# FFN operand feeding: pre-split sums for products 5 and 6 stored for ten of the eleven pairs, pacing by real split work, and rescheduled sums

A Trainium2 kernel in Tile, reviewed for correctness before it was run.

## The reference

~~~python
import math
import jax, jax.numpy as jnp
from jax import lax
import numpy as np
D_MODEL = 1024
BATCH = 1
SEQ = 1024
DEPTH = 1
PLE_DIM = 256
D_FF = 2816
EPS = 1e-6
GLA_HEADS = 4
GLA_DK = 128
GLA_DV = 256
GLA_LOWRANK = 16
GLA_TAU = 16.0
GLA_CHUNK = 64
DSA_HEADS = 8
DSA_LATENT = 128
IDX_HEADS = 8
IDX_DIM = 64
TOPK_MAX = 256
Q_BLOCK = 128
REL_BUCKETS = 32
REL_MAX_DIST = 128
IN_SIZES = (
    GLA_HEADS * GLA_DK,
    GLA_HEADS * GLA_DK,
    GLA_HEADS * GLA_DV,
    GLA_HEADS * GLA_DV,
    GLA_LOWRANK,
    DSA_HEADS * DSA_LATENT,
    DSA_LATENT,
    IDX_HEADS * IDX_DIM,
    IDX_DIM,
    IDX_HEADS,
    2 * D_MODEL,
)
D_IN = sum(IN_SIZES)
kernel_name = "gla_dsa_parallel_hybrid_macaron"
def rms_norm(x, g):
    xf = x.astype(jnp.float32)
    y = xf * lax.rsqrt(jnp.mean(xf * xf, axis=-1, keepdims=True) + EPS)
    return (y * g.astype(jnp.float32)).astype(x.dtype)
def swiglu(x, w_in, w_out):
    gate, up = jnp.split(x @ w_in, 2, axis=-1)
    return (jax.nn.silu(gate) * up) @ w_out
def t5_bucket(dist):
    max_exact = REL_BUCKETS // 2
    d = jnp.maximum(dist, 0)
    ratio = jnp.maximum(d, 1).astype(jnp.float32) / max_exact
    large = max_exact + (jnp.log(ratio) / math.log(REL_MAX_DIST / max_exact)
                         * (REL_BUCKETS - max_exact)).astype(jnp.int32)
    large = jnp.minimum(large, REL_BUCKETS - 1)
    return jnp.where(d < max_exact, d, large)
def gla_chunked(q, k, v, log_a):
    B, H, S, dk = q.shape
    dv = v.shape[-1]
    C = GLA_CHUNK
    N = S // C
    def to_chunks(t):
        return jnp.moveaxis(t.reshape(B, H, N, C, t.shape[-1]), 2, 0)
    causal = jnp.tril(jnp.ones((C, C), dtype=bool))[:, :, None]
    def step(state, inp):
        qi, ki, vi, gi = inp
        b = jnp.cumsum(gi.astype(jnp.float32), axis=2)
        o_inter = jnp.einsum('bhtd,bhde->bhte', qi * jnp.exp(b), state)
        diff = b[:, :, :, None, :] - b[:, :, None, :, :]
        decay = jnp.exp(jnp.where(causal, diff, -jnp.inf))
        scores = jnp.einsum('bhtd,bhsd,bhtsd->bhts', qi, ki, decay)
        o_intra = jnp.einsum('bhts,bhse->bhte', scores, vi)
        b_last = b[:, :, -1:, :]
        k_dec = ki * jnp.exp(b_last - b)
        new_state = (jnp.exp(b_last[:, :, 0, :])[..., None] * state
                     + jnp.einsum('bhsd,bhse->bhde', k_dec, vi))
        return new_state, o_inter + o_intra
    state0 = jnp.zeros((B, H, dk, dv), jnp.float32)
    _, out = lax.scan(step, state0, (to_chunks(q), to_chunks(k), to_chunks(v), to_chunks(log_a)))
    return jnp.moveaxis(out, 0, 2).reshape(B, H, S, dv)
def dsa_attention(q, c_kv, q_idx, k_idx, w_idx, rel_bias):
    B, S, H, dc = q.shape
    top_k = min(TOPK_MAX, S // 4)
    nb = S // Q_BLOCK
    key_pos = jnp.arange(S, dtype=jnp.int32)
    bidx = jnp.arange(B)[:, None, None]
    def blocks(t):
        return jnp.moveaxis(t.reshape(B, nb, Q_BLOCK, *t.shape[2:]), 1, 0)
    def one_block(args):
        blk, qb, qib, wb = args
        q_pos = blk * Q_BLOCK + jnp.arange(Q_BLOCK, dtype=jnp.int32)
        dots = jnp.einsum('bthd,bsd->bths', qib, k_idx).astype(jnp.float32) * (IDX_DIM ** -0.5)
        w = wb.astype(jnp.float32) * (IDX_HEADS ** -0.5)
        score = jnp.einsum('bths,bth->bts', jax.nn.relu(dots), w)
        causal = key_pos[None, :] <= q_pos[:, None]
        score = jnp.where(causal[None], score, -jnp.inf)
        _, sel = lax.top_k(score, top_k)
        valid = sel <= q_pos[None, :, None]
        kv_sel = c_kv[bidx, sel]
        bias = rel_bias[t5_bucket(q_pos[None, :, None] - sel)]
        logits = (jnp.einsum('bthc,btkc->bthk', qb, kv_sel).astype(jnp.float32) * (dc ** -0.5)
                  + jnp.moveaxis(bias, -1, 2).astype(jnp.float32))
        logits = jnp.where(valid[:, :, None, :], logits, -jnp.inf)
        probs = jax.nn.softmax(logits, axis=-1)
        return jnp.einsum('bthk,btkc->bthc', probs.astype(kv_sel.dtype), kv_sel)
    out = lax.map(one_block, (jnp.arange(nb, dtype=jnp.int32), blocks(q), blocks(q_idx), blocks(w_idx)))
    return jnp.moveaxis(out, 0, 1).reshape(B, S, H, dc)
def hybrid_mixer(u, w_in, alpha_w, alpha_b, gla_norm_g, gla_w_out, ckv_g, dsa_w_out, rel_bias, w_out):
    B, S, _ = u.shape
    split_pts = np.cumsum(IN_SIZES)[:-1].tolist()
    (gq, gk, gv, gr, ga, dq, dkv, iq, ik, iw, gates) = jnp.split(u @ w_in, split_pts, axis=-1)
    def heads(t, n):
        return t.reshape(B, S, n, -1).transpose(0, 2, 1, 3)
    log_a = jax.nn.log_sigmoid((ga @ alpha_w + alpha_b).astype(jnp.float32)) / GLA_TAU
    o = gla_chunked(heads(gq, GLA_HEADS) * (GLA_DK ** -0.5), heads(gk, GLA_HEADS),
                    heads(gv, GLA_HEADS), heads(log_a, GLA_HEADS))
    o = rms_norm(o, gla_norm_g.reshape(GLA_HEADS, 1, GLA_DV)).astype(u.dtype)
    o = o.transpose(0, 2, 1, 3).reshape(B, S, GLA_HEADS * GLA_DV) * jax.nn.silu(gr)
    y_gla = o @ gla_w_out
    c_kv = rms_norm(dkv, ckv_g)
    od = dsa_attention(dq.reshape(B, S, DSA_HEADS, DSA_LATENT), c_kv,
                       iq.reshape(B, S, IDX_HEADS, IDX_DIM), ik, iw, rel_bias)
    y_dsa = od.reshape(B, S, DSA_HEADS * DSA_LATENT) @ dsa_w_out
    g_gla, g_dsa = jnp.split(jax.nn.sigmoid(gates), 2, axis=-1)
    return (g_gla * y_gla + g_dsa * y_dsa) @ w_out
def setup_inputs(seed: int = 0) -> dict:
    key = jax.random.key(seed)
    ks = jax.random.split(key, 24)
    L, D, F = DEPTH, D_MODEL, D_FF
    def dense(k, shape, fan_in):
        return jax.random.normal(k, shape, jnp.float32) * (fan_in ** -0.5)
    def gain(k, shape):
        return 1.0 + 0.05 * jax.random.normal(k, shape, jnp.float32)
    return {
        "x": jax.random.normal(ks[0], (BATCH, SEQ, D), jnp.float32),
        "p": jax.random.normal(ks[1], (DEPTH, BATCH, SEQ, PLE_DIM), jnp.float32),
        "ffn1_norm": gain(ks[2], (L, D)),
        "ffn1_w_in": dense(ks[3], (L, D, 2 * F), D),
        "ffn1_w_out": dense(ks[4], (L, F, D), F),
        "mix_norm": gain(ks[5], (L, D)),
        "mix_w_in": dense(ks[6], (L, D, D_IN), D),
        "gla_alpha_w": dense(ks[7], (L, GLA_LOWRANK, GLA_HEADS * GLA_DK), GLA_LOWRANK),
        "gla_alpha_b": 0.1 * jax.random.normal(ks[8], (L, GLA_HEADS * GLA_DK), jnp.float32),
        "gla_out_norm": gain(ks[9], (L, GLA_HEADS * GLA_DV)),
        "gla_w_out": dense(ks[10], (L, GLA_HEADS * GLA_DV, D), GLA_HEADS * GLA_DV),
        "ckv_norm": gain(ks[11], (L, DSA_LATENT)),
        "dsa_w_out": dense(ks[12], (L, DSA_HEADS * DSA_LATENT, D), DSA_HEADS * DSA_LATENT),
        "rel_bias": 0.5 * jax.random.normal(ks[13], (REL_BUCKETS, DSA_HEADS), jnp.float32),
        "mix_w_out": dense(ks[14], (L, D, D), D),
        "ffn2_norm": gain(ks[15], (L, D)),
        "ffn2_w_in": dense(ks[16], (L, D, 2 * F), D),
        "ffn2_w_out": dense(ks[17], (L, F, D), F),
        "ple_norm": gain(ks[18], (L, D)),
        "ple_w_gate": dense(ks[19], (L, D, D), D),
        "ple_w_proj": dense(ks[20], (L, PLE_DIM, D), PLE_DIM),
        "final_norm": gain(ks[21], (D,)),
    }
def reference(x, p, ffn1_norm, ffn1_w_in, ffn1_w_out, mix_norm, mix_w_in, gla_alpha_w, gla_alpha_b,
              gla_out_norm, gla_w_out, ckv_norm, dsa_w_out, rel_bias, mix_w_out, ffn2_norm, ffn2_w_in,
              ffn2_w_out, ple_norm, ple_w_gate, ple_w_proj, final_norm):
    h = x
    for i in range(DEPTH):
        h = h + 0.5 * swiglu(rms_norm(h, ffn1_norm[i]), ffn1_w_in[i], ffn1_w_out[i])
        h = h + hybrid_mixer(rms_norm(h, mix_norm[i]), mix_w_in[i], gla_alpha_w[i], gla_alpha_b[i],
                             gla_out_norm[i], gla_w_out[i], ckv_norm[i], dsa_w_out[i], rel_bias,
                             mix_w_out[i])
        h = h + 0.5 * swiglu(rms_norm(h, ffn2_norm[i]), ffn2_w_in[i], ffn2_w_out[i])
        hn = rms_norm(h, ple_norm[i])
        h = h + jax.nn.sigmoid(hn @ ple_w_gate[i]) * (p[i] @ ple_w_proj[i])
    return rms_norm(h, final_norm)
_drawn_inputs = setup_inputs
def setup_inputs(seed=0):
    import zlib
    import numpy as np
    out = dict(_drawn_inputs(seed))
    spreads = {}
    factors = {'gla_alpha_b': 4.714,
     'gla_out_norm': 11.206,
     'ckv_norm': 8.0,
     'ffn2_norm': 3.299,
     'ple_norm': 55.328}
    for name, (base, spread) in spreads.items():
        noise = np.random.default_rng([zlib.crc32(name.encode()), seed]).standard_normal(out[name].shape)
        drawn = base * np.exp(spread * noise) if base else spread * noise
        out[name] = __import__('jax').numpy.asarray(drawn.astype(out[name].dtype))
    for name, factor in factors.items():
        out[name] = (out[name] * factor).astype(out[name].dtype)
    return out
~~~

## The kernel before

This version passed the check below.

Parts that the change does not touch are left out, as marked.

~~~python
import collections
import math
from contextlib import ExitStack
import numpy as np
import concourse.bass as bass
import concourse.tile as tile
from concourse import mybir
F32 = mybir.dt.float32
FR = mybir.dt.float32r
U8 = mybir.dt.uint8
I32 = mybir.dt.int32
AF = mybir.ActivationFunctionType
ALU = mybir.AluOpType
AX = mybir.AxisListType
NOSYNC = mybir.DependencyInfo(mybir.DependencyClass.NoSync, mybir.DependencyReason.DATA)
PSUM = bass.MemoryType.PSUM
DRAM = bass.MemoryType.DRAM
P = 128
T = 1024
KD = 8
NF = 22
KP = KD // 2
FP = NF // 2
WINDOWS = ((0, 4), (4, 8), (8, 11))
ORDER = (0, 1, 2, 3, 4, 5, 6, 7)
AHEAD = 4
EPS = 1e-6
TOPK_PACE = 7.0
LAT_SHARE = 0.99
H = 4
LEVELS = (1, 2, 4, 8, 16, 32, 64)
AH = 8
SCALE = 128.0 ** -0.5
LOW31 = 2 ** 31 - 1
TINY = 2.0 ** -126
SIGNED = 6
TOPK_ROUND = 5.0
FUTURE = -2.0e38
NEG = -1.0e30
SEVEN = (1, 5, 6, 3, 7, 2, 4)
BLOCKS = ((1, 1), (2, 1), (1, 2), (2, 2)), ((1, 1), (1, 2), (2, 1), (2, 2))
BANK = {1: 0, 6: 0, 7: 0, 4: 0, 5: 1, 3: 1, 2: 2}
G1, GM, G2, GP, GF, GO = (8 * i for i in range(6))
GAB, GCK, NG = 48, 52, 53
MISC, IQ, DKV, GQ, GK, GV, DQ, GR, GT = 0, 1, 5, 6, 10, 14, 22, 30, 38
def F(ap):
    return ap.bitcast(F32)
class Layer:
    def __init__(self, tc, a):
        self.tc, self.nc, self.a = tc, tc.nc, a
        self.pe = None
        self.te, self.ve, self.ac, self.pl = (_InOrder(tc, getattr(tc.nc, e)) for e in ("tensor", "vector", "scalar", "gpsimd"))
    def pool(self, name, bufs=1, side=None, space=None):
        kw = {}
        if space is not None:
            kw["space"] = space
        if space is not DRAM:
            kw["reuse_waits"] = "tile"
        if side is not None:
            kw["side"] = side
        cm = self.tc.tile_pool(name=name, bufs=bufs, **kw)
        return cm
    def unit(self, pool, tag, name, dtype=F32, bufs=None, shape=(P, T)):
        kw = {} if bufs is None else {"bufs": bufs}
        return pool.tile(list(shape), dtype, tag=tag, name=name, **kw)
    def banks(self, **tags):
        if self.pe is not None:
            self.pe.close()
        self.pe = ExitStack()
        self.pp = self.pe.enter_context(self.pool("ps" + "".join(tags), space=PSUM))
        self.tags = tags
        self.turn = {"d": 0, "s": 0}
    def psum(self, shape, dtype, tag=None, name=None):
        if tag in self.tags:
            return self.pp.tile(shape, dtype, tag=tag, name=name, bufs=self.tags[tag])
        more = {"d": "e", "s": "t"}[tag]
        own = {"d": 2, "s": 1}[tag]
        n = own + self.tags.get(more, 0)
        i = self.turn[tag]
        self.turn[tag] = (i + 1) % n
        if i < own:
            return self.pg.tile(shape, dtype, tag=tag, name=name, bufs=own)
        return self.pp.tile(shape, dtype, tag=more, name=name, bufs=self.tags[more])
    def raw(self, src, kt, small=None):
        if small is not None:
            raw = small.tile([P, kt * P], F32, tag="m", name="wr")
        else:
            raw = self.wp.tile([P, kt * P], F32, tag="wr", name="wr", bufs=4)
        self.nc.sync.dma_start(raw, src)
        return raw
    def weight(self, src, kt, small=None, ac=None, eng=None, raw=None):
# ... lines 92 to 94 left out
        if small is not None:
            wh, wl = (small.tile([P, kt * P], FR, tag="m", name=n) for n in ("wh", "wl"))
        else:
            wh, wl = (self.wp.tile([P, kt * P], FR, tag="w", name=n, bufs=5) for n in ("wh", "wl"))
        (ac or nc.scalar).activation(wh, raw, AF.Copy)
        (eng or self.weng).tensor_tensor(wl, raw, F(wh), op=ALU.subtract)
        return wh, wl
    def dense(self, src, kt, xs, w=None, halves=(0, 1), te=None, mid=None, order=None):
        te = te or self.nc.tensor
        wh, wl = w or self.weight(src, kt)
        ps = {h: self.psum([P, 512], F32, tag="d", name="pd") for h in halves}
        for i, k in enumerate(order or range(kt)):
            self.column(te, ps, (wh, wl), k, xs[k], i == 0, i == kt - 1)
            if mid is not None and i == kt - 3:
                next(mid, None)
        return [(slice(h * 512, h * 512 + 512), ps[h]) for h in halves]
    def column(self, te, ps, w, k, x, first, last):
        (wh, wl), (xh, xl) = w, x
        ks = slice(k * P, (k + 1) * P)
        for ww, moving in ((wh, (xh, xl)), (wl, (xh,))):
            for h in ps:
                for v in moving:
                    te.matmul(ps[h], ww[:, ks], v[:, h * 512:h * 512 + 512],
                              start=first and ww is wh and v is xh, stop=last and ww is wl)
    def split(self, src, pool, tag, gain=None, ac=None, eng=None):
        ac, eng = ac or self.nc.scalar, eng or self.nc.vector
        xh = pool.tile([P, T], FR, tag=tag, name="xh")
        xl = pool.tile([P, T], FR, tag=tag, name="xl")
        if gain is None:
            ac.activation(xh, src, AF.Copy)
            eng.tensor_tensor(xl, src, F(xh), op=ALU.subtract)
        else:
            g = self.gains[:, gain:gain + 1]
            ac.activation(xh, src, AF.Copy, scale=g)
            eng.scalar_tensor_tensor(xl, src, g, F(xh), op0=ALU.mult, op1=ALU.subtract)
        return xh, xl
    def rfactor(self, ss, n, out, direct=True, c0=0, c1=8):
        for _ in self.rsteps(ss, n, out, self.nc.tensor, direct, c0, c1):
            pass
    def rsteps(self, ss, n, out, te, direct=True, c0=0, c1=8):
        nc = self.nc
        nb = c1 - c0
        r = self.rp.tile([P, 8], F32, tag="r8", name="r8", bufs=2)[:, :nb]
# ... lines 138 to 155 left out
        rt = self.rp.tile([P, P], F32, tag="rt", name="rt", bufs=1)
        nc.vector.tensor_copy(rt[:nb, :], pt[:nb, :P])
        row = self.dr.tile([nb, P], F32, name="d_r")
# ... lines 159 to 161 left out
    def products(self, a, w, plain):
        jobs = [_Job(a[w + "i"][f], KP, f < plain) for f in range(NF)]
        for wi, (k0, k1) in enumerate(WINDOWS):
            jobs += [_Job(a[f"{w}o{wi}"][n], k1 - k0) for n in range(KP)]
        return jobs
    def start(self, jobs, between=None):
# ... lines 168 to 171 left out
    def load7(self, between=None):
        if self.loaded < len(self.jobs):
            j = self.jobs[self.loaded]
            self.loaded += 1
            for r, row in ((1, (1, 1)), (0, (2, 1))) if between else ((0, (2, 1)), (1, (1, 1))):
                t = self.wp.tile([P, 1024], F32, tag="wr", name="wr", bufs=4)
# ... lines 178 to 183 left out
    def sums7(self, job, step, eng=None):
        if job >= len(self.jobs):
            return
        j = self.jobs[job]
        p, x, y, op = (
            (5, (2, 1), (2, 2), ALU.add), (6, 5, (1, 1), ALU.subtract),
            (3, (1, 2), 6, ALU.subtract), (7, (1, 1), (2, 1), ALU.subtract))[step]
        x, y = (j.blk[v] if isinstance(v, tuple) else j.w[v] for v in (x, y))
        if p != 7:
            j.w[p] = self.wsp.tile([P, 512], F32, tag="ws", name="ws")[:, :j.n]
        (eng or self.pl).tensor_tensor(j.w[p], x, y, op=op)
    def headrest(self, src, n):
        w = self.wp.tile([P, 2, 512], FR, tag="w", name="w", bufs=5)
        self.ac.activation(w[:, 0, :n], src, AF.Copy)
        self.ve.tensor_tensor(w[:, 1, :n], src, F(w[:, 0, :n]), op=ALU.subtract)
        return w
    def split7(self):
        job, q = self.next
        if job < len(self.jobs):
            j = self.jobs[job]
            self.ready.append(self.headrest(j.blk[BLOCKS[job][q]] if j.plain else j.w[SEVEN[q]], j.n))
            self.next = (job, q + 1) if q < (3 if j.plain else 6) else (job + 1, 0)
    def seven(self, job):
        j, ps = self.jobs[job], {}
        for q, p in enumerate(SEVEN):
            at = BANK[p]
            new = at not in ps
            if new:
                ps[at] = self.psum([P, 512], F32, tag="d", name="pd")
            w = self.ready.pop(0)
            for i in range(j.n // P):
                x = j.ops[p][i]
                for ww, half in ((0, 0), (0, 1), (1, 0)):
                    self.te.matmul(ps[at], w[:, ww, i * P:(i + 1) * P], x[:, half * 512:half * 512 + 512],
                                   start=new and i == 0 and ww == 0 and half == 0,
                                   stop=(i + 1) * P == j.n and ww == 1, skip_group_check=True)
            j.done(p, ps[at])
            self.split7()
            step = q - 3 if job == self.plain else q
            if 0 <= step < 4:
                self.sums7(job + 1, step, self.ve if job in self.crowded else None)
            if step == 3:
                self.load7()
            for f in self.todo.pop((job, q), []):
                f()
            yield q
    def later(self, job, q, f):
        self.todo[job + q // 7, q % 7].append(f)
    def head(self, src, pool, tag, gain=None):
        o = pool.tile([P, T], FR, tag=tag, name="xo")
# ... lines 234 to 238 left out
    def rest(self, o, src, gain=None):
        if gain is None:
            self.ve.tensor_tensor(o[:, 512:], src, F(o[:, :512]), op=ALU.subtract)
        else:
            self.ve.scalar_tensor_tensor(o[:, 512:], src, gain, F(o[:, :512]), op0=ALU.mult, op1=ALU.subtract)
    def part(self, src, pool, tag):
        o = self.head(src, pool, tag)
        self.rest(o, src)
        return o
    def ffn(self, x, square, R, rs, gain2, d, keep, pool, hp, xa, follow, beside=None):
        nc = self.nc
        plain = self.plain
        lo, hi = slice(0, 512), slice(512, 1024)
        self.crowded = (NF - 1, NF)
        place = x.place
        def m(name="m"):
            return pool.tile([P, 512], F32, tag="m", name=name)
        if plain:
            self.split7()
            x.tile(0)
            self.split7()
            x.tile(1)
            self.split7()
            self.split7()
            for j in range(2, KD):
                x.tile(j)
# ... lines 265 to 271 left out
            x.scaled()
            x.bare(6)
            self.split7()
            self.split7()
            self.load7()
            for i in range(3):
                self.sums7(plain, i, self.ve)
            x.bare(7)
            x.bare(4)
        ops = [{p: [None] * (k1 - k0) for p in SEVEN} for k0, k1 in WINDOWS]
        H = [None] * KD
        hid, ts, sp = d["hid"], d["ts"], d["sp"]
        def source(p, j):
            t, h = {1: (hid[2 * j], lo), 2: (hid[2 * j + 1], lo), 3: (hid[2 * j + 1], hi), 5: (ts[2 * j], lo),
                    4: (ts[2 * j], hi), 6: (ts[2 * j + 1], lo), 7: (ts[2 * j + 1], hi)}[p]
            return t[:, h]
        def feed(wi):
            k0, k1 = WINDOWS[wi]
            todo = [(p, i) for p in SEVEN for i in range(k1 - k0)]
            n, asked = len(todo), []
            def ask():
                while todo and len(asked) < 6:
                    p, i = todo.pop(0)
                    t = None
                    if wi or p not in (5, 6):
                        t = m("b")
                        nc.sync.dma_start(t, source(p, k0 + i))
                    asked.append((t, p, i))
            ask()
            yield 0
            for c in range(n):
                ask()
                t, p, i = asked.pop(0)
                if t is None:
                    pl, tag = place(p)
                    ops[wi][p][i] = o = pl.tile([P, T], FR, tag=tag, name="xo")
                    nc.sync.dma_start(F(o), sp[2 * i + p - 5])
                else:
                    ops[wi][p][i] = self.part(t, *place(p))
                yield c + 1
        def bring(n):
            for j in (2 * n, 2 * n + 1):
                H[j] = hp.tile([P, T], F32, tag="h", name="hr")
                nc.sync.dma_start(H[j], (keep or self.a["xT"])[j])
        us = {}
        def sums(f, at=0):
            b1, b2 = us.pop(f - 1), us.pop(f)
            def apart(p, src):
                if f < 2 * WINDOWS[0][1]:
                    xh, xl = (pool.tile([P, 512], FR, tag="m", name="m") for _ in range(2))
                    self.ac.activation(xh, src, AF.Copy)
                    self.ve.tensor_tensor(xl, src, F(xh), op=ALU.subtract)
                    for h, t in ((lo, xh), (hi, xl)):
                        nc.sync.dma_start(sp[f - 1 + p - 5][:, h], F(t))
            ta, tb = (hp.tile([P, T], F32, tag="h", name="ts") for _ in range(2))
            self.later(f + 1, at + 2, lambda: (
                self.ve.tensor_tensor(ta[:, lo], b1[:, hi], b1[:, lo], op=ALU.subtract),
                self.pl.tensor_tensor(tb[:, hi], b2[:, hi], b1[:, hi], op=ALU.subtract)))
            self.later(f + 1, at + 4, lambda: self.ve.tensor_tensor(tb[:, lo], b2[:, hi], ta[:, lo], op=ALU.subtract))
            self.later(f + 1, at + 5, lambda: (
                self.pl.tensor_tensor(ta[:, hi], b2[:, lo], tb[:, lo], op=ALU.subtract),
                nc.sync.dma_start(ts[f - 1], ta), nc.sync.dma_start(ts[f], tb)))
            self.later(f + 1, at + 3, lambda: apart(5, ta[:, lo]))
            self.later(f + 1, at + 5, lambda: apart(6, tb[:, lo]))
        def hidden(f):
            g = pool.tile([P, T], F32, tag="t", name="g")
            if f == 0:
                us[f] = pool.tile([P, T], F32, tag="t", name="u")
            tt = self.ve.tensor_tensor
            def times_r(t, h):
                (self.ve if f in self.crowded else self.pl).tensor_tensor(t, t, R[:, h], op=ALU.mult)
            def final(A):
                u = us[f]
                self.ve.scalar_tensor_tensor(u[:, lo], A, 0.5, g[:, lo], op0=ALU.mult, op1=ALU.mult)
                nc.sync.dma_start(hid[f], u)
                if f % 2:
                    sums(f)
            def done(p, ps):
                if p == 5 and f:
                    us[f] = hp.tile([P, T], F32, tag="h", name="u")
# ... lines 352 to 359 left out
                elif p == 4:
                    self.ve.scalar_tensor_tensor(u[:, hi], u[:, hi], 0.5, g[:, hi], op0=ALU.mult, op1=ALU.mult)
                    self.ac.activation(g[:, lo], g[:, lo], AF.Silu)
                    times_r(g[:, lo], lo)
                    self.later(f + 1, 1, lambda: final(ps))
                else:
                    h = lo if p == 2 else hi
# ... lines 367 to 376 left out
            held = []
            return done if f or plain else first
        def added(n, begin):
            def done(p, ps):
                i, h = {1: (0, lo), 5: (1, hi), 6: (0, hi), 3: (0, hi), 7: (1, hi), 2: (0, lo), 4: (1, lo)}[p]
                if begin and p == 1:
                    for x in (2 * n, 2 * n + 1):
                        H[x] = hp.tile([P, T], F32, tag="h", name="hr")
                t = H[2 * n + i][:, h]
                if begin and p in (1, 5, 6, 4):
                    self.ac.activation(t, ps, AF.Copy)
                else:
                    self.ve.tensor_tensor(t, t, ps, op=ALU.add)
            return done
        def late(x, h):
            t = m()
            nc.sync.dma_start(t, (keep or self.a["xT"])[x][:, h])
            self.later(NF + 2, 2 * x + (h is hi), lambda: self.ve.tensor_tensor(H[x][:, h], H[x][:, h], t, op=ALU.add))
        for f in range(plain, NF):
            self.jobs[f].ops = x.xs
        for wi in range(len(WINDOWS)):
            for n in range(KP):
                j = self.jobs[NF + wi * KP + n]
                j.ops, j.done = ops[wi], added(n, wi == 0 and n == 0)
        pps, ws = [], []
        def matmuls(f, kp, i, a, h, first, last):
            w, o, ps = ws[f][a + 1, i + 1], x.alone[2 * kp + i, h], pps[f][a, h]
            ks = slice(kp * P, (kp + 1) * P)
            for ww, v in ((0, 0), (0, 512), (1, 0)):
                self.te.matmul(ps, w[:, ww, ks], o[:, v:v + 512], start=first and ww == 0 and v == 0,
                               stop=last and ww == 1)
        def evacuate(f):
            g = pool.tile([P, T], F32, tag="t", name="g")
            u = us[f] = (pool.tile([P, T], F32, tag="t", name="u") if f + 1 < plain else
                         hp.tile([P, T], F32, tag="h", name="u"))
# ... lines 412 to 419 left out
        if plain:
            pps.append({(a, h): self.psum([P, 512], F32, tag="d", name="pd") for a in range(2) for h in (0, 512)})
            ws.append({b: self.ready.pop(0) for b in BLOCKS[0]})
            for kp in range(KP):
                for a, i in ((a, i) for a in range(2) for i in range(2)) if kp == KP - 1 else \
                        ((a, i) for i in range(2) for a in range(2)):
                    for h in (0, 512):
                        matmuls(0, kp, i, a, h, kp == 0 and i == 0, kp == KP - 1 and i == 1)
            pps.append({})
            ws.append({b: self.ready.pop(0) for b in BLOCKS[1]})
            for a, h in ((0, 0), (0, 512), (1, 0), (1, 512)):
# ... lines 431 to 439 left out
                for kp in range(KP):
                    for i in range(2):
                        matmuls(1, kp, i, a, h, kp == 0 and i == 0, kp == KP - 1 and i == 1)
            for _ in range(3):
                self.split7()
            self.sums7(plain, 3, self.ve)
            self.split7()
            self.later(plain, 0, lambda: (x.heads(7), x.rests(7)))
            self.later(plain, 1, lambda: (x.heads(4), x.rests(4, (0, 1))))
            self.later(plain, 2, lambda: (x.rests(4, (2, 3)), evacuate(1)))
        else:
            end = KD - 1
            self.later(0, 0, lambda: (x.tile(end, (0,)), x.bare(7, (KP - 1,))))
            self.later(0, 1, lambda: (x.heads(7), x.rests(7), x.tile(end, (1,))))
            self.later(0, 2, lambda: (next(rs), x.bare(4, (KP - 1,)), x.heads(4)))
            self.later(0, 3, lambda: x.rests(4))
        feeds, made, turn = None, 0, 0
        follow, raws, xn = list(follow), [], None
        for job in range(plain, len(self.jobs)):
            if job < NF:
                self.jobs[job].done = hidden(job)
            out = job - NF
            last = job == len(self.jobs) - 1
            if out + 1 in (0, KP, 2 * KP):
                wi = (out + 1) // KP
                made, turn = 0, 0
                total, freed = 7 * (WINDOWS[wi][1] - WINDOWS[wi][0]), self.jobs[job].n // P
            if out == 2 * KP:
                square, Rn, rsn = self.squares(pool)
                xn = [None] * KD
            def take(*js):
                for j in js:
                    xn[j] = self.split(H[j], xa, "x", gain2 + j, self.ac, self.ve)
            for q in self.seven(job):
                if feeds is not None and out + 1 not in (-1, KP - 1, 2 * KP - 1):
                    turn += 1
                    while made < min(total, -(-total * turn // 13), freed * turn):
                        made = next(feeds)
                    if made == total:
                        feeds = None
                if out + 2 in (0, KP, 2 * KP) and q == 5:
                    feeds = feed((out + 2) // KP)
                    next(feeds)
                if 0 <= out < KP - 1 and q == 2:
                    bring(out + 1)
                if out == 1 and q in (3, 5):
                    for h in (lo, hi):
                        late(q // 4, h)
                if out > 2 * KP and q in (2, 4):
                    j = 2 * (out - 2 * KP - 1) + (q == 4)
                    square(j, H[j])
                    if j < 2:
                        take(j)
                if last:
                    if q < len(follow):
                        raws.append(self.raw(follow[q], KD))
                    if q in (4, 6) and raws:
                        self.first.append(self.weight(None, KD, ac=self.ac, eng=self.ve, raw=raws.pop(0)))
                    take(*{0: (2,), 3: (3, 4), 5: (5,), 6: (6, 7)}.get(q, ()))
                    if q == 2 and beside is not None:
                        beside()
        for j in (KD - 2, KD - 1):
            square(j, H[j])
        return H, xn, Rn, rsn
    def squares(self, tpool):
        ss = self.unit(self.rp, "ss", "ss", bufs=1)
        R = self.unit(self.rp, "R", "R", bufs=1)
# ... lines 507 to 514 left out
    def run(self):
        tc, nc, a = self.tc, self.nc, self.a
        es = ExitStack()
        cp = es.enter_context(self.pool("const"))
        self.rp = cp
        self.pg = es.enter_context(self.pool("psg", space=PSUM))
        self.dr = dr = es.enter_context(self.pool("dr", space=DRAM))
        self.weng = nc.vector
        d = {}
        for nm, n in (("h", 8), ("q", 4), ("k", 4), ("v", 8), ("sgr", 8), ("dq", 8), ("gate", 16),
                      ("og", 16), ("od", 16), ("hid", NF), ("h2", KD)):
            d[nm] = [dr.tile([P, T], F32, name=f"d_{nm}{i}") for i in range(n)]
        d["sp"] = [dr.tile([P, T], F32, name=f"d_sp{i}") for i in range(2 * KP)]
        d["ts"] = [dr.tile([P, T], F32, name=f"d_ts{i}") for i in range(NF)]
        d["dkv"] = dr.tile([P, T], F32, name="d_dkv")
        d["bias"] = dr.tile([P, AH, 256], F32, name="d_bias")
        d["rel"] = dr.tile([AH, 384], F32, name="d_rel")
        self.banks(e=5)
        ew = ExitStack()
        self.wp = ew.enter_context(self.pool("w1", side="right"))
        ex = ExitStack()
        xp = ex.enter_context(self.pool("x", bufs=16, side="right"))
        ef = ExitStack()
        hp = _Tagged(ef.enter_context(self.pool("h1")), {"h": 8})
        fp = self.wsp = _Tagged(ef.enter_context(self.pool("f1")), {"xb": 12, "t": 3, "m": 7, "ws": 3})
        self.gains = cp.tile([P, NG], F32, name="gains")
# ... lines 541 to 543 left out
        def load(j):
            hj = self.unit(hp, "h", f"h{j}")
            nc.sync.dma_start(hj, a["xT"][j])
            hs.append(hj)
        self.start(self.products(a, "w1", 2), [lambda: load(0), lambda: load(1)])
        for j in range(2, KD):
            load(j)
        self.load7()
        self.ident = cp.tile([P, P], F32, name="ident")
        nc.sync.dma_start(self.ident, a["consts"][:, 0:128])
        self.ones = cp.tile([P, P], F32, name="ones")
        nc.vector.memset(self.ones, 1.0)
        self.mhalf = cp.tile([P, 16], F32, name="mhalf")
        nc.vector.memset(self.mhalf, -0.5)
        x = _Operands(self, hs, G1, True, lambda p: (xp, "x") if p < 5 else (fp, "xb"))
        hs, xs, R, rs = self.ffn(x, *self.squares(fp), GM, d, None, fp, hp, xp, (a["wm"][MISC], a["wm"][IQ]))
        for j in range(KD):
# ... lines 561 to 569 left out
        ea = ExitStack()
        at = ea.enter_context(self.pool("at"))
        gates = self.project([(GT + i, d["gate"][i], AF.Sigmoid) for i in range(16)], xs, R, mv)
        self.weave(self.latent(d, mk, at), gates, LAT_SHARE)
        ea.close()
        em.close()
# ... lines 576 to 587 left out
        fp = None
        x = _Operands(self, hs, G2, False, lambda p: (yp, "x") if p in (1, 2, 3, 5) else (fp, "xb"))
        square, R, rs = self.squares(mg)
        self.wsp = _Halves(mg)
# ... lines 592 to 610 left out
        def embedding():
            for j in range(2):
                pj = self.unit(fp, "t", "pj")
                nc.sync.dma_start(pj, a["pT"][j])
                pxs.append(self.split(pj, fp, "xb"))
        hs, xs, R, rs = self.ffn(x, square, R, rs, GP, d, d["h2"], fp, hp, yp, (a["wpg"][0], a["wpg"][1]), embedding)
        ss = self.unit(fp, "xb", "ss")
        Rf = self.unit(fp, "xb", "Rf")
        for half in range(2):
            cs = slice(half * 512, half * 512 + 512)
            def gate(n):
                return self.dense(a["wpg"][n], KD, xs, halves=(half,))[0][1]
# ... lines 623 to 666 left out
    def weave(self, first, second, share):
        c1 = c2 = 0.0
        while True:
            if c2 * share <= c1 * (1 - share):
                got = next(second, None)
                if got is not None:
                    c2 += got
                    continue
# ... lines 675 to 681 left out
    def mixer_in(self, xs, R, d, mk, mv):
# ... lines 683 to 685 left out
        cm = mk.tile([P, P], F32, name="cm")
        nc.sync.dma_start(cm, a["consts"][:, 256:384])
        self.m1 = mk.tile([P, 256], F32, name="m1")
# ... lines 689 to 699 left out
        self.misc = misc = mi.tile([P, T], F32, name="misc")
        for hs, pm in first[0]:
            nc.vector.tensor_tensor(misc[:, hs], pm, R[:, hs], op=ALU.mult)
        zero = mv.tile([P, T], F32, tag="ev", name="zero", bufs=2)
        nc.vector.memset(zero, 0.0)
        kst = mx.tile([P, T], FR, name="kst")
        kz0 = mx.tile([P, T], FR, name="kz0")
        kz1 = mx.tile([P, T], FR, name="kz1")
        klo = mx.tile([P, T], FR, tag="rl", name="klo", bufs=2)
        lo, hi = slice(0, 64), slice(64, 128)
        nc.scalar.activation(kst[lo], misc[lo], AF.Copy)
        nc.scalar.activation(kz0[lo], misc[lo], AF.Copy)
        nc.scalar.activation(kz0[hi], zero[hi], AF.Copy)
        nc.scalar.activation(kz1[lo], zero[lo], AF.Copy)
        nc.vector.tensor_tensor(klo[lo], misc[lo], F(kst[lo]), op=ALU.subtract)
        nc.sync.dma_start(F(kst[hi]), F(klo[lo]))
        nc.sync.dma_start(F(kz1[hi]), F(kz0[lo]))
        iw = mx.tile([P, 8, 8], F32, name="iw")
        sc = [None, None] + [mk.tile([P, (b + 1) * P], F32, name=f"sc{b}") for b in range(2, 8)]
        self.sc = sc
        def index_query(n):
            q = mv.tile([P, T], F32, tag="ev", name="iq", bufs=2)
            for hs, pq in proj(IQ + n) if n else first[1]:
                nc.vector.tensor_tensor(q[:, hs], pq, R[:, hs], op=ALU.mult)
            qh = [mx.tile([P, T], FR, tag="qh", name="qh", bufs=4) for _ in range(2)]
            ql = mx.tile([P, T], FR, tag="ql", name="ql", bufs=2)
            nc.scalar.activation(qh[0][lo], q[lo], AF.Copy)
            nc.scalar.activation(qh[1][hi], q[hi], AF.Copy)
            nc.vector.tensor_tensor(ql[lo], q[lo], F(qh[0][lo]), op=ALU.subtract)
            nc.vector.tensor_tensor(ql[hi], q[hi], F(qh[1][hi]), op=ALU.subtract)
            nc.sync.dma_start(F(qh[0][hi]), F(qh[0][lo]))
            nc.sync.dma_start(F(qh[1][lo]), F(qh[1][hi]))
            return qh, ql
        def index_score(n, qh, ql):
            for b in range(2, 8):
                nk = (b + 1) * P
                bs = slice(b * P, (b + 1) * P)
                for i in range(2):
                    h = 2 * n + i
                    cols = [(c, min(c + 512, nk)) for c in range(0, nk, 512)]
                    if b == 4:
                        cols = [(0, 384), (384, 640)]
# ... lines 742 to 746 left out
                    r = mx.tile([P, T], F32, tag="rl", name="relu", bufs=2)
# ... lines 748 to 765 left out
        dkv = mv.tile([P, T], F32, tag="ev", name="dkv", bufs=2)
# ... lines 767 to 781 left out
        for t, _ in enumerate(self.project(todo, xs, R, mv)):
            while spent < TOPK_PACE * (t + 1):
                got = next(rounds, None)
                if got is None:
                    break
                spent += got
            if t < 24 and t % 6 == 5:
                while next(gla):
                    pass
        for _ in rounds:
            pass
        eg.close()
    def topk(self, sc, cm, mv):
# ... lines 795 to 797 left out
        def small(name, dtype=F32):
            return mv.tile([P, 6], dtype, name=f"k_{name}")
# ... lines 800 to 802 left out
        junk = [mv.tile([P, T], U8, name=f"k_junk{i}") for i in range(2)]
# ... lines 804 to 811 left out
        def count(bit, signed):
            blocks = by_sign if signed else range(2, SIGNED)
            c = slice(blocks[0] - 2, blocks[-1] - 1)
            if bit < 31:
                ve.tensor_scalar(cand[:, c], key[:, c], 1 << bit, None, op0=ALU.bitwise_or)
                ve.tensor_tensor(ti[:, c], cand[:, c], flip[:, c], op=ALU.bitwise_xor)
            for b in blocks:
                x, n = slice(b - 2, b - 1), (b + 1) * P
                if signed:
                    nc.scalar.activation(junk[1][:, :n], sc[b], AF.Sign, bias=t[:, x], accum_out=s[:, x])
# ... lines 822 to 824 left out
        def update(bit, signed):
            c = slice(SIGNED - 2, 6) if signed else slice(0, SIGNED - 2)
            ve.tensor_tensor(t[:, c], s[:, c], thr[:, c], op=ALU.is_ge)
            ve.tensor_scalar(inc[:, c], t[:, c], -2.0 ** 31 if bit == 31 else 2.0 ** bit, None, op0=ALU.mult)
# ... lines 829 to 835 left out
        for bit in range(31, -1, -1):
# ... lines 837 to 841 left out
            yield TOPK_ROUND
        c = slice(SIGNED - 2, 6)
        nc.vector.tensor_scalar(flip[:, c], flip[:, c], -2 ** 31, None, op0=ALU.bitwise_xor)
        junk = junk[0]
# ... lines 846 to 863 left out
        for b in bl:
            n, c = (b + 1) * P, slice(b - 2, b - 1)
            nc.vector.tensor_scalar(junk[:, :n], sc[b], nx[:, c], None, op0=ALU.is_ge, op1=ALU.add,
                                    accum_out=s[:, c])
# ... lines 868 to 870 left out
        for b in bl:
            n, c = (b + 1) * P, slice(b - 2, b - 1)
            le = junk[:, :n]
            eq, cum = (mv.tile([P, T], F32, tag="ev", name=nm, bufs=2)[:, :n] for nm in ("eq", "cum"))
# ... lines 875 to 878 left out
            nc.vector.scalar_tensor_tensor(eq, cum, need[:, c], eq, op0=ALU.is_le, op1=ALU.mult)
            nc.vector.tensor_tensor(eq, le, eq, op=ALU.subtract)
            nc.vector.tensor_scalar(sc[b], eq, NEG, None, op0=ALU.mult)
            yield n / 150
    def project(self, todo, xs, R, mv):
        nc = self.nc
        for w, dst, kind in todo:
            z = mv.tile([P, T], F32, tag="ev", name="z", bufs=2)
            for hs, pz in self.dense(self.a["wm"][w], KD, xs):
                if kind == "q":
                    nc.vector.scalar_tensor_tensor(z[:, hs], pz, SCALE, R[:, hs], op0=ALU.mult, op1=ALU.mult)
                else:
                    nc.vector.tensor_tensor(z[:, hs], pz, R[:, hs], op=ALU.mult)
            if kind is not None and kind != "q":
                nc.scalar.activation(z, z, kind)
            nc.sync.dma_start(dst, z)
            yield 10.4
    def gla(self, d, gp):
        nc, a = self.nc, self.a
        c8 = "p (c t) -> p c t"
        lm = gp.tile([P, len(LEVELS), 64], U8, name="lm")
        lf = gp.tile([P, len(LEVELS) * 64], F32, tag="A", name="lf", bufs=1)
        nc.sync.dma_start(lf, a["consts"][:, 1024:])
        nc.vector.tensor_copy(lm, lf.rearrange("p (l t) -> p l t", t=64))
        aw = gp.tile([P, H * P], F32, name="aw")
        nc.sync.dma_start(aw, a["alpha_w"])
        BUFS = {"e": 3, "X": 2, "o": 2}
        def u(tag, shape=(P, T), dtype=F32):
            return gp.tile(list(shape), dtype, tag=tag, name=f"g_{tag}", bufs=BUFS.get(tag, 1))
        def quarters(n=P):
            for g in range(2):
                yield slice(g * 4, g * 4 + 4), self.psum([P, 4, n], F32, tag="s", name="pq"), range(4 * g, 4 * g + 4)
        for h in range(H):
            q, k = u("q"), u("k")
# ... lines 913 to 915 left out
            for g in range(2):
                gs = slice(g * 512, g * 512 + 512)
                pz = self.psum([P, 512], F32, tag="s", name="pz")
                nc.tensor.matmul(pz, aw[:, h * P:(h + 1) * P], self.misc[:, gs], start=True, stop=True)
# ... lines 920 to 922 left out
            nc.scalar.activation(e, e, AF.Ln, bias=self.ones[:, 0:1])
            nc.vector.scalar_tensor_tensor(z, z, 0.0, e, op0=ALU.min, op1=ALU.subtract)
            b = u("b")
            for c in range(8):
# ... lines 927 to 929 left out
            V = u("V", shape=(P, 8, 256))
# ... lines 931 to 938 left out
            A = u("A", shape=(P, 8, P))
# ... lines 940 to 945 left out
            for li, m in enumerate(LEVELS):
                nn = T // (2 * m)
                v3 = lambda t: t.rearrange("p (n j) -> p n j", j=2 * m)
                E, X = u("e"), u("X")
# ... lines 950 to 968 left out
            dec = gp.tile([P, 8], F32, tag="dec", name="dec", bufs=2)
# ... lines 970 to 984 left out
            S = u("S", shape=(P, 8, 256))
# ... lines 986 to 1029 left out
    def latent(self, d, mk, at):
        nc, a = self.nc, self.a
        BUFS = {"l": 5, "pt": 4, "q": 4, "ct": 2}
        def u(tag, shape=(P, T), dtype=F32):
            return at.tile(list(shape), dtype, tag=tag, name=f"a_{tag}", bufs=BUFS.get(tag, 1))
# ... lines 1035 to 1038 left out
        J = u("l")[:, :P]
# ... lines 1040 to 1045 left out
        X = u("pt", shape=(P, 4, 256))
# ... lines 1047 to 1066 left out
        ckh = at.tile([P, 8, P], FR, name="ckh")
        ckl = at.tile([P, 8, P], FR, name="ckl")
# ... lines 1069 to 1077 left out
        for pair in range(AH // 2):
            qs = []
            bias = at.tile([P, 2, 256], F32, tag="bias", name="bias", bufs=2)
# ... lines 1081 to 1085 left out
            for b in range(8):
# ... lines 1087 to 1090 left out
                for i in range(2):
# ... lines 1092 to 1101 left out
                    nm = at.tile([P, 256], F32, tag="nm", name="nm", bufs=4)
# ... lines 1103 to 1106 left out
                    st = at.tile([P, 6], F32, tag="st", name="st", bufs=4)
# ... lines 1108 to 1149 left out
                oh = at.tile([P, 256], FR, tag="oh", name="oh", bufs=2)
                ol = at.tile([P, 256], FR, tag="ol", name="ol", bufs=2)
# ... lines 1152 to 1158 left out
    def reload(self, src, pool):
        nc = self.nc
        xs = []
        for j in range(KD):
            xh = pool.tile([P, T], FR, tag="x", name="xh")
            xl = pool.tile([P, T], FR, tag="x", name="xl")
# ... lines 1165 to 1168 left out
    def mixer_out(self, d, mg, xp, yp, hp, x, square, begin):
# ... lines 1170 to 1172 left out
        for n in range(KD):
            g = mg.tile([P, T], F32, tag="t", name="g")
            nc.sync.dma_start(g, d["gate"][n])
            y = hp.tile([P, T], F32, tag="h", name=f"y{n}")
# ... lines 1177 to 1180 left out
        for n in range(KD):
            g = mg.tile([P, T], F32, tag="t", name="g")
# ... lines 1183 to 1189 left out
        for n in range(KD):
# ... lines 1191 to 1194 left out
            h = hs[n] = hp.tile([P, T], F32, tag="h", name=f"hm{n}")
# ... lines 1196 to 1207 left out
            x.tile(n)
# ... lines 1209 to 1215 left out
class _InOrder:
    def __init__(self, tc, eng):
        self.tc, self.eng, self.last = tc, eng, None
    def __getattr__(self, name):
        def call(*args, **kw):
            ins = getattr(self.eng, name)(*args, **kw)
            if self.last is not None:
                self.tc.add_manual_dep(ins.ins, self.last, NOSYNC, reason="program order")
# ... lines 1224 to 1229 left out
class _Halves:
    def __init__(self, pool):
        self.pool, self.half = pool, None
    def tile(self, shape, dtype, tag, name):
        if self.half is None:
            t = self.pool.tile([P, T], dtype, tag="t", name=name)
# ... lines 1236 to 1283 left out
class _Tagged:
    def __init__(self, pool, bufs):
        self.p, self.b = pool, bufs
    def tile(self, shape, dtype, tag=None, name=None, bufs=None):
        return self.p.tile(shape, dtype, tag=tag, name=name, bufs=bufs or self.b.get(tag, 1))
# ... lines 1289 to 1347 left out
def kernel(**inputs):
# ... lines 1349 to 1352 left out
    aps = {n: nc.dram_tensor(n, v.shape, mybir.dt.from_np(v.dtype), kind="ExternalInput").ap()
           for n, v in arrays.items()}
    aps["out"] = nc.dram_tensor("out", (KD, P, T), F32, kind="ExternalOutput").ap()
# ... lines 1356 to 1361 left out
~~~

## The change

The second FFN matmul takes seven operand products per pair of hidden tiles. The change stores the operands of products 5 and 6 already split into high and low parts for the first ten pairs rather than the first four, so all three windows can load them straight into their slots by DMA. `dues` then paces `feed` by the operands that still need splitting, the half of `ts` that is no longer read is not written, and weight sums near each window change move to the vector engine.

~~~diff
--- before.py
+++ after.py
@@ -248,9 +248,9 @@
     def ffn(self, x, square, R, rs, gain2, d, keep, pool, hp, xa, follow, beside=None):
         nc = self.nc
         plain = self.plain
         lo, hi = slice(0, 512), slice(512, 1024)
-        self.crowded = (NF - 1, NF)
+        self.crowded = [NF + w * KP - i for w in range(len(WINDOWS)) for i in (1, 0)]
         place = x.place
         def m(name="m"):
             return pool.tile([P, 512], F32, tag="m", name=name)
         if plain:
@@ -280,21 +280,28 @@
             x.bare(4)
         ops = [{p: [None] * (k1 - k0) for p in SEVEN} for k0, k1 in WINDOWS]
         H = [None] * KD
         hid, ts, sp = d["hid"], d["ts"], d["sp"]
+        def apart(p, j):
+            return p in (5, 6) and j < FP - 1
         def source(p, j):
             t, h = {1: (hid[2 * j], lo), 2: (hid[2 * j + 1], lo), 3: (hid[2 * j + 1], hi), 5: (ts[2 * j], lo),
                     4: (ts[2 * j], hi), 6: (ts[2 * j + 1], lo), 7: (ts[2 * j + 1], hi)}[p]
             return t[:, h]
+        def dues(wi):
+            k0, k1 = WINDOWS[wi]
+            split = [not apart(p, j) for p in SEVEN for j in range(k0, k1)]
+            n = sum(split)
+            return [sum(sum(split[:c + 1]) <= min(n, -(-n * t // 12)) for c in range(len(split))) for t in range(14)]
         def feed(wi):
             k0, k1 = WINDOWS[wi]
             todo = [(p, i) for p in SEVEN for i in range(k1 - k0)]
             n, asked = len(todo), []
             def ask():
                 while todo and len(asked) < 6:
                     p, i = todo.pop(0)
                     t = None
-                    if wi or p not in (5, 6):
+                    if not apart(p, k0 + i):
                         t = m("b")
                         nc.sync.dma_start(t, source(p, k0 + i))
                     asked.append((t, p, i))
             ask()
@@ -304,9 +311,9 @@
                 t, p, i = asked.pop(0)
                 if t is None:
                     pl, tag = place(p)
                     ops[wi][p][i] = o = pl.tile([P, T], FR, tag=tag, name="xo")
-                    nc.sync.dma_start(F(o), sp[2 * i + p - 5])
+                    nc.sync.dma_start(F(o), sp[2 * (k0 + i) + p - 5])
                 else:
                     ops[wi][p][i] = self.part(t, *place(p))
                 yield c + 1
         def bring(n):
@@ -315,25 +322,25 @@
                 nc.sync.dma_start(H[j], (keep or self.a["xT"])[j])
         us = {}
         def sums(f, at=0):
             b1, b2 = us.pop(f - 1), us.pop(f)
-            def apart(p, src):
-                if f < 2 * WINDOWS[0][1]:
+            def store(p, src):
+                if apart(p, f // 2):
                     xh, xl = (pool.tile([P, 512], FR, tag="m", name="m") for _ in range(2))
                     self.ac.activation(xh, src, AF.Copy)
                     self.ve.tensor_tensor(xl, src, F(xh), op=ALU.subtract)
                     for h, t in ((lo, xh), (hi, xl)):
-                        nc.sync.dma_start(sp[f - 1 + p - 5][:, h], F(t))
+                        nc.sync.dma_start(sp[2 * (f // 2) + p - 5][:, h], F(t))
             ta, tb = (hp.tile([P, T], F32, tag="h", name="ts") for _ in range(2))
-            self.later(f + 1, at + 2, lambda: (
+            self.later(f + 1, 2, lambda: (
                 self.ve.tensor_tensor(ta[:, lo], b1[:, hi], b1[:, lo], op=ALU.subtract),
                 self.pl.tensor_tensor(tb[:, hi], b2[:, hi], b1[:, hi], op=ALU.subtract)))
-            self.later(f + 1, at + 4, lambda: self.ve.tensor_tensor(tb[:, lo], b2[:, hi], ta[:, lo], op=ALU.subtract))
-            self.later(f + 1, at + 5, lambda: (
-                self.pl.tensor_tensor(ta[:, hi], b2[:, lo], tb[:, lo], op=ALU.subtract),
-                nc.sync.dma_start(ts[f - 1], ta), nc.sync.dma_start(ts[f], tb)))
-            self.later(f + 1, at + 3, lambda: apart(5, ta[:, lo]))
-            self.later(f + 1, at + 5, lambda: apart(6, tb[:, lo]))
+            part = hi if apart(5, f // 2) else slice(0, T)
+            self.later(f + 1, 3, lambda: store(5, ta[:, lo]))
+            self.later(f + 1, 4, lambda: self.ve.tensor_tensor(tb[:, lo], b2[:, hi], ta[:, lo], op=ALU.subtract))
+            self.later(f + 1, 5, lambda: (
+                self.pl.tensor_tensor(ta[:, hi], b2[:, lo], tb[:, lo], op=ALU.subtract), store(6, tb[:, lo]),
+                nc.sync.dma_start(ts[f - 1][:, part], ta[:, part]), nc.sync.dma_start(ts[f][:, part], tb[:, part])))
         def hidden(f):
             g = pool.tile([P, T], F32, tag="t", name="g")
             if f == 0:
                 us[f] = pool.tile([P, T], F32, tag="t", name="u")
@@ -463,8 +470,9 @@
             if out + 1 in (0, KP, 2 * KP):
                 wi = (out + 1) // KP
                 made, turn = 0, 0
                 total, freed = 7 * (WINDOWS[wi][1] - WINDOWS[wi][0]), self.jobs[job].n // P
+                due = dues(wi)
             if out == 2 * KP:
                 square, Rn, rsn = self.squares(pool)
                 xn = [None] * KD
             def take(*js):
@@ -472,9 +480,9 @@
                     xn[j] = self.split(H[j], xa, "x", gain2 + j, self.ac, self.ve)
             for q in self.seven(job):
                 if feeds is not None and out + 1 not in (-1, KP - 1, 2 * KP - 1):
                     turn += 1
-                    while made < min(total, -(-total * turn // 13), freed * turn):
+                    while made < min(total, due[turn], freed * turn):
                         made = next(feeds)
                     if made == total:
                         feeds = None
                 if out + 2 in (0, KP, 2 * KP) and q == 5:
@@ -523,9 +531,9 @@
         d = {}
         for nm, n in (("h", 8), ("q", 4), ("k", 4), ("v", 8), ("sgr", 8), ("dq", 8), ("gate", 16),
                       ("og", 16), ("od", 16), ("hid", NF), ("h2", KD)):
             d[nm] = [dr.tile([P, T], F32, name=f"d_{nm}{i}") for i in range(n)]
-        d["sp"] = [dr.tile([P, T], F32, name=f"d_sp{i}") for i in range(2 * KP)]
+        d["sp"] = [dr.tile([P, T], F32, name=f"d_sp{i}") for i in range(2 * (FP - 1))]
         d["ts"] = [dr.tile([P, T], F32, name=f"d_ts{i}") for i in range(NF)]
         d["dkv"] = dr.tile([P, T], F32, name="d_dkv")
         d["bias"] = dr.tile([P, AH, 256], F32, name="d_bias")
         d["rel"] = dr.tile([AH, 384], F32, name="d_rel")
~~~

## The check

The check is the build for the chip, then a run in the instruction-level simulator with its race detector on. The run must end, and the outputs must be finite and agree with the reference within bounds. The ways it can end:

A. it passes
B. a data race: two accesses to the same memory (SBUF, PSUM or DRAM) that nothing orders, a PSUM bank conflict among them
C. a semaphore race: a wait that different increments can meet, or an increment or clear that is not ordered with a wait and can change what the wait sees
D. deadlock or hang: instructions wait on each other for ever, whether the build finds the cycle, the simulator stops, or the run times out
E. NaN or inf turns up in an output or on the way
F. wrong values: finite, but they differ from the reference by more than the check allows
G. a read of memory that was never written or still holds another tile's data, or an access out of bounds
H. the build refuses the kernel: no space, an operand or instruction that the hardware rules do not allow, or a check of the builder such as low-precision accumulation
I. the chip stops the program with an error

## The review, before the run

**Storage and indices of `sp`.** `apart(p, j)` holds for p in (5, 6) and j < FP - 1 = 10. The largest index is 2*9 + 1 = 19, and `d["sp"]` now has 20 tiles. The writer uses `sp[2 * (f // 2) + p - 5]` and the reader `sp[2 * (k0 + i) + p - 5]`, so they agree in every window. Safe.

**Partial `ts` writes.** When a pair is apart, only `hi` of `ts` is written. `source` reads `lo` of `ts` only for p = 5 and 6, and those now come from `sp`. Pair 10 is not apart, so it writes the full width. Safe.

**Pacing.**
- `due` has indices 0 to 13. In windows 0 and 1, n = 20 and `due[12]` = 28. In window 2, n = 17 and `due[12]` = 21.
- `freed * turn` is 48 by then, so `feeds` becomes None at turn 12 and `due[14]` is never read.
- Window 0 makes 2, 8, 12, 15, 17, 18, 20 over the first seven turns. Job out = 0 needs 4 at turn 7 and 28 at turn 13, so no operand is None.

**Operand slots.** At turns 2 and 3 the new tiles cover products 1, 5 and then 6, whose old slots the same steps have freed. Window 2 makes 9 at turn 3 and 10 at turn 4, again behind the frees. Safe.

**`m` slots.** Each store takes two of seven. The last store is at job 20, step 5, and the first `feed` then asks for four `m` tiles. Pair 10 stores nothing. Probably safe.

**`crowded`.** It is now {21, 22, 25, 26, 29, 30}. It only picks the engine for `sums7` and `times_r`, and f = 21 behaves as before. Safe.

**Ordering of DRAM traffic.** Tile tracks `sp`, `ts` and `hid`. Window 2 is fed from job 28, well after the f = 21 sums in job 22.

**Scheduling inside `sums` (least trust).** The old code queued its work at `at + 2`, `at + 3`, `at + 4` and `at + 5`. The new code queues at a fixed 2, 3, 4 and 5, while the signature still says `def sums(f, at=0)`.

For ordinary f, `final` runs at `later(f + 1, 1, ...)`, so step 2 is still ahead. FFN2 has `plain` = 0 and takes this path for every pair, so it is unaffected.

In FFN1, jobs 0 and 1 are plain, and f = 1 is finished by `self.later(plain, 2, lambda: (x.rests(4, (2, 3)), evacuate(1)))`. That callback runs at job 2, step 2. `us[1]` is set only inside `evacuate`, and `sums(1)` pops it at once, so `sums(1)` cannot run before this callback.

The loop is `for f in self.todo.pop((job, q), []): f()`. The list for (2, 2) has already been popped when `sums(1)` calls `self.later(2, 2, ...)`. The new entry goes into a fresh list that nobody pops. The earlier version can only have worked if this call passed a positive `at`; the call itself is in the lines left out, and the new body ignores that argument.

The lost callback is the one that writes `ta[:, lo]` and `tb[:, hi]`. At (2, 3), `store(5, ta[:, lo])` still runs, because `apart(5, 0)` is true. Its activation reads `ta[:, lo]`, which nothing has written. At (2, 4), `tb[:, lo]` is computed from the same bytes, and at (2, 5) `tb[:, hi]` goes to `ts[1]` unwritten.

`ta` and `tb` come from the eight-slot `h` tag, whose slots held earlier tiles, so the read meets bytes of an earlier tile or unwritten memory. The scheduler could instead stop at build. The later write of `ta[:, hi]` depends on `tb[:, lo]`, which itself reads `ta`, so a cycle over the slot is possible.

**Numerics.** The arithmetic of the sums and of the high/low split is unchanged.

Chances: A 12, B 2, C 1, D 10, E 5, F 4, G 54, H 11, I 1.

Forecast: G

## The result

The version failed with a data race.

~~~text
RaceCondition: Single-core race (core 0)
READ(ts_758) without proper synchronization with prior op WRITE(h4_255) that updates DMAHW7_49 to 16, but this READ only waited on DMAHW7_49 >= 0. Both are SDMA packets (numbered per (queue, engine) ring, over the whole run, in the order their producers registered them): prior is packets on HWDGE queue of SP (qSPDynamicHW) engines 0,1,2,3,4,5,6,7,8,9,10,11,12,13,14,15 (#7 on engine 0); current is packets on HWDGE queue of SP (qSPDynamicHW) engines 0,1,2,3,4,5,6,7,8,9,10,11,12,13,14,15 (#14 on engine 0): same ring (engine 0), but no packet from #7 up to (not including) #14 carries DMB, and a bi [cut]
Prior Instruction I-256 :  SP DMACopy out=[dt.float32@h4_255_set:[[1024, 128], [1, 1024]]] in=[dt.float32@xT_set+524288:[[1024, 128], [1, 1024]]] queue=qSPDynamicHW mode=Copy oob_is_err=True cce_op=AluOpType.bypass single_packet=False ant_dge_precooked=True  update:S[DMAHW7_49]+=16
Current Instruction I-833 :  SP DMACopy wait:S[DMAHW6_49]>=16 out=[dt.float32@d_ts1_202_set+512:[[1024, 128], [1, 512]]] in=[dt.float32@ts_758_set+512:[[1024, 128], [1, 512]]] queue=qSPDynamicHW mode=Copy oob_is_err=True cce_op=AluOpType.bypass single_packet=False ant_dge_precooked=True  update:S[DMAHW6_49]+=16
~~~

## The repair

A later version passed the same check. Against the failing version:

~~~diff
--- before.py
+++ after.py
@@ -291,19 +291,19 @@
             k0, k1 = WINDOWS[wi]
             split = [not apart(p, j) for p in SEVEN for j in range(k0, k1)]
             n = sum(split)
             return [sum(sum(split[:c + 1]) <= min(n, -(-n * t // 12)) for c in range(len(split))) for t in range(14)]
         def feed(wi):
             k0, k1 = WINDOWS[wi]
             todo = [(p, i) for p in SEVEN for i in range(k1 - k0)]
             n, asked = len(todo), []
             def ask():
-                while todo and len(asked) < 6:
+                while todo and sum(t is not None for t, _, _ in asked) < 6:
                     p, i = todo.pop(0)
                     t = None
                     if not apart(p, k0 + i):
                         t = m("b")
                         nc.sync.dma_start(t, source(p, k0 + i))
                     asked.append((t, p, i))
             ask()
             yield 0
             for c in range(n):
@@ -325,25 +325,25 @@
             b1, b2 = us.pop(f - 1), us.pop(f)
             def store(p, src):
                 if apart(p, f // 2):
                     xh, xl = (pool.tile([P, 512], FR, tag="m", name="m") for _ in range(2))
                     self.ac.activation(xh, src, AF.Copy)
                     self.ve.tensor_tensor(xl, src, F(xh), op=ALU.subtract)
                     for h, t in ((lo, xh), (hi, xl)):
                         nc.sync.dma_start(sp[2 * (f // 2) + p - 5][:, h], F(t))
             ta, tb = (hp.tile([P, T], F32, tag="h", name="ts") for _ in range(2))
-            self.later(f + 1, 2, lambda: (
+            self.later(f + 1, at + 2, lambda: (
                 self.ve.tensor_tensor(ta[:, lo], b1[:, hi], b1[:, lo], op=ALU.subtract),
                 self.pl.tensor_tensor(tb[:, hi], b2[:, hi], b1[:, hi], op=ALU.subtract)))
             part = hi if apart(5, f // 2) else slice(0, T)
-            self.later(f + 1, 3, lambda: store(5, ta[:, lo]))
-            self.later(f + 1, 4, lambda: self.ve.tensor_tensor(tb[:, lo], b2[:, hi], ta[:, lo], op=ALU.subtract))
-            self.later(f + 1, 5, lambda: (
+            self.later(f + 1, at + 3, lambda: store(5, ta[:, lo]))
+            self.later(f + 1, at + 4, lambda: self.ve.tensor_tensor(tb[:, lo], b2[:, hi], ta[:, lo], op=ALU.subtract))
+            self.later(f + 1, at + 5, lambda: (
                 self.pl.tensor_tensor(ta[:, hi], b2[:, lo], tb[:, lo], op=ALU.subtract), store(6, tb[:, lo]),
                 nc.sync.dma_start(ts[f - 1][:, part], ta[:, part]), nc.sync.dma_start(ts[f][:, part], tb[:, part])))
         def hidden(f):
             g = pool.tile([P, T], F32, tag="t", name="g")
             if f == 0:
                 us[f] = pool.tile([P, T], F32, tag="t", name="u")
             tt = self.ve.tensor_tensor
             def times_r(t, h):
                 (self.ve if f in self.crowded else self.pl).tensor_tensor(t, t, R[:, h], op=ALU.mult)
~~~

## Which parts matter

Each of these was run through the same check:

- only the part of the repair at lines 300 to 300 (from `while todo and len(asked) < 6:`) of the failing version: failed with a data race, as before
- only the part of the repair at lines 334 to 334 (from `self.later(f + 1, 2, lambda: (`) of the failing version: passed the check
- only the part of the repair at lines 338 to 340 (from `self.later(f + 1, 3, lambda: store(5, ta[:, lo]))`) of the failing version: failed with a data race, as before

## Why

**Fault.** `sums` took its start step from the argument `at`. The change replaced `at + 2` by a fixed 2: `self.later(f + 1, 2, lambda: (`. The argument stayed in `def sums(f, at=0)` but was no longer used.

For f = 1 in the first FFN this is too late. `plain` is 2 there, and the pair is finished by `self.later(plain, 2, lambda: (x.rests(4, (2, 3)), evacuate(1)))`, which runs at job 2, step 2. `us[1]` is assigned in `evacuate`, and `sums(1)` pops it, so `sums(1)` cannot run earlier. Its first callback is queued for (f + 1, 2) = (2, 2). That list has already been taken out by `for f in self.todo.pop((job, q), []):`. The append makes a new list under the same key, and the loop does not come back to that step in this FFN. The callback is lost without an error.

The lost callback writes `ta[:, lo]` and `tb[:, hi]`. The callbacks for steps 3, 4 and 5 still run. The last one stores both tiles with `part` = `hi`, because `apart(5, 0)` holds.

**The message.** The reading DMA, I-833, sends `ts_758_set+512`, 512 columns, to `d_ts1_202_set+512`. That is `ts[f][:, part]` with f = 1, so `ts_758` is `tb` and the half is `tb[:, hi]`. The prior write, I-256, loads `xT_set+524288`; 524288 is 4 × 128 × 1024, the load of `h4`. `tb` has the tag `h` and received bytes that `h4` had held.

No instruction wrote `tb[:, hi]`, so the DMA had no producer of those bytes to wait for. Its printed wait is on `DMAHW6_49`, while the load updates `DMAHW7_49`. The tool adds that sharing a ring without a DMB does not order the two.

**Repair.** The line `self.later(f + 1, at + 2, lambda: (` cures the fault; alone it passed. It puts the first callback in a list that is still to be popped, so both halves gain their writers. It does not merely quiet the detector.

The call for f = 1 is in lines left out, but the runs narrow the value it passes. Zero would lose the callback again. With 2 or more the writes would come after the fixed step 3, where `store(5, ta[:, lo])` reads. The pass of this line alone therefore points to `at` = 1: both callbacks then share (2, 3), the writing one queued first.

Lines 338 to 340 (`at + 3`, `at + 4`, `at + 5`) restore the old spacing. Alone they failed as before, since the first callback stayed lost. Line 300, which counts only operands loaded through an `m` tile in `ask`, concerns prefetch depth. Alone it also failed as before.

**Not settled.** `store(5, ta[:, lo])` reads an unwritten half too, and it is queued earlier. The evidence does not show why that read was not the one reported, nor what I-833's wait on `DMAHW6_49` stands for. Whether another check would have objected with the race detector off is not run.

## On a chip

Yes, by the code: `ta[:, lo]` and `tb[:, hi]` would never be computed, so the split operand for product 5 of the first pair and everything derived from it would come from stale SBUF bytes, and the output would be wrong whichever way the race falls. The DMA page of the Trainium skill also says that sharing an engine and queue does not order a read behind an earlier write, so the race is real in principle; no chip run is shown.

## The review in hindsight

The review named the cause but chose another letter. The deciding step was right: "The list for (2, 2) has already been popped when `sums(1)` calls `self.later(2, 2, ...)`", and it listed the unwritten `tb[:, hi]` going to `ts[1]`, which is the access reported.

The step from fault to symptom stopped short at "so the read meets bytes of an earlier tile or unwritten memory". That statement holds, but the review treated the missing write as a question of what the bytes hold, or of whether the build would stop, and gave a data race 2 in 100. It did not ask what the reading DMA would wait for. A half with no writer gives its reader no producer to wait on, while the slot's earlier contents came from `nc.sync.dma_start(hj, a["xT"][j])` on the same queue. The eight-slot `h` tag, which the review mentions, showed that this earlier writer could be a DMA, so a race deserved a large share beside G.

The code alone did not fix which report comes first. The possible slot cycle that the review raised did not appear as a build failure.

## What to carry to other kernels

When callbacks are queued by step, check that each one is queued before its step's list is popped, above all when a callback queues others for the step it is running in; an append after the pop is lost in silence. When an offset argument is removed from a schedule, look for every caller that passed a value other than the default. A lost write to a reused slot can be reported as a race against the slot's earlier DMA, because the reader has no producer of its bytes to wait for.
